# A change to a kernel

A Trainium2 kernel in raw Bass. Each change is traced through the code before it is run; then its result is given, and at the end why.

## The inputs

From the reference program:

~~~python
D_MODEL = 1024
BATCH = 1
SEQ = 512
DEPTH = 1
CHUNK = 64
CONV_CH = 512
CONV_WIDTH = 31
N_HEADS = 8
HEAD_DIM = 64
N_KV = 2
ATTN_W = N_HEADS * HEAD_DIM
IDX_HEADS = 8
IDX_DIM = 32
TOPK_MAX = 256
Q_BLOCK = 128
REL_BUCKETS = 32
REL_MAX_DIST = 128
N_GROUPS = 4
EXPERTS_PER_GROUP = 8
N_EXPERTS = N_GROUPS * EXPERTS_PER_GROUP
EXPERT_FF = 256
TOP_IN_GROUP = 2
EPS = 1e-6
SPLITS = (2 * CONV_CH, ATTN_W, N_KV * HEAD_DIM, N_KV * HEAD_DIM,
          IDX_HEADS * IDX_DIM, IDX_DIM, IDX_HEADS, D_MODEL, D_MODEL)
IN_COLS = 2 * CONV_CH + ATTN_W + 2 * N_KV * HEAD_DIM + IDX_HEADS * IDX_DIM + IDX_DIM + IDX_HEADS + 2 * D_MODEL
kernel_name = "hybrid_conv_dsa_hmoe_block"
_drawn_inputs = setup_inputs
def setup_inputs(seed: int = 0) -> dict:
    key = jax.random.key(seed)
    ks = jax.random.split(key, 24)
    nrm = lambda k, shape, scale: jax.random.normal(k, shape, jnp.float32) * scale
    D = D_MODEL
    return {
        "x": nrm(ks[0], (BATCH, SEQ, D), 1.0),
        "g_mix": 1.0 + nrm(ks[1], (DEPTH, D), 0.01),
        "w_in": nrm(ks[2], (DEPTH, D, IN_COLS), D ** -0.5),
        "conv_w": nrm(ks[3], (DEPTH, CONV_WIDTH, CONV_CH), CONV_WIDTH ** -0.5),
        "conv_b": nrm(ks[4], (DEPTH, CONV_CH), 0.01),
        "conv_ln_g": 1.0 + nrm(ks[5], (DEPTH, CONV_CH), 0.01),
        "conv_ln_b": nrm(ks[6], (DEPTH, CONV_CH), 0.01),
        "w_conv_out": nrm(ks[7], (DEPTH, CONV_CH, D), CONV_CH ** -0.5),
        "w_attn_out": nrm(ks[8], (DEPTH, ATTN_W, D), ATTN_W ** -0.5),
        "w_out": nrm(ks[9], (DEPTH, D, D), D ** -0.5),
        "rel_bias": nrm(ks[10], (REL_BUCKETS, N_HEADS), 0.5),
        "g_ffn": 1.0 + nrm(ks[11], (DEPTH, D), 0.01),
        "w_group_router": nrm(ks[12], (DEPTH, D, N_GROUPS), D ** -0.5),
        "b_group_router": nrm(ks[13], (DEPTH, N_GROUPS), 0.01),
        "w_expert_router": nrm(ks[14], (DEPTH, N_GROUPS, D, EXPERTS_PER_GROUP), D ** -0.5),
        "b_expert_router": nrm(ks[15], (DEPTH, N_GROUPS, EXPERTS_PER_GROUP), 0.01),
        "w_e_gate": nrm(ks[16], (DEPTH, N_EXPERTS, D, EXPERT_FF), D ** -0.5),
        "w_e_up": nrm(ks[17], (DEPTH, N_EXPERTS, D, EXPERT_FF), D ** -0.5),
        "w_e_down": nrm(ks[18], (DEPTH, N_EXPERTS, EXPERT_FF, D), EXPERT_FF ** -0.5),
        "g_final": 1.0 + nrm(ks[19], (D,), 0.01),
    }
def setup_inputs(seed=0):
    import zlib
    import numpy as np
    out = dict(_drawn_inputs(seed))
    spreads = {}
    factors = {'conv_ln_g': 16.42,
     'conv_ln_b': 15.753,
     'b_group_router': 23.119,
     'b_expert_router': 15.564,
     'g_final': 32.144,
     'g_mix': 3.13,
     'conv_b': 2.685,
     'g_ffn': 5.189}
    for name, (base, spread) in spreads.items():
        noise = np.random.default_rng([zlib.crc32(name.encode()), seed]).standard_normal(out[name].shape)
        drawn = base * np.exp(spread * noise) if base else spread * noise
        out[name] = __import__('jax').numpy.asarray(drawn.astype(out[name].dtype))
    for name, factor in factors.items():
        out[name] = (out[name] * factor).astype(out[name].dtype)
    return out
~~~

## The kernel

This version passes the check below. Parts that the changes do not touch are left out, as marked.

~~~python
from contextlib import ExitStack
import numpy as np
import concourse.bass as bass
from concourse import mybir
F32 = mybir.dt.float32
BF16 = mybir.dt.bfloat16
I32 = mybir.dt.int32
U32 = mybir.dt.uint32
ALU = mybir.AluOpType
ACT = mybir.ActivationFunctionType
AX = mybir.AxisListType.X
P = 128
BANK = 512
NEG = -3.0e38
MASKED = -1.0e30
EPS = 1e-6
CHUNK = 64
HEAD_DIM = 64
TOPK = 128
BIG_ROW = 4096
BUCKET_STARTS = [0, 1, 2, 3, 4, 5, 6, 7, 8, 12, 16, 23, 32, 46, 64, 91]
def bucket_runs(lowest, highest):
    ends = [s - 1 for s in BUCKET_STARTS[1:]] + [1 << 20]
    runs = []
    for k in range(15, -1, -1):
        runs.append((-ends[k], -max(BUCKET_STARTS[k], 1), 16 + k))
    for k in range(16):
        runs.append((BUCKET_STARTS[k], ends[k], k))
    clipped = [(max(a, lowest), min(b, highest), k) for a, b, k in runs]
    return [(a, b, k) for a, b, k in clipped if a <= b]
def spread(ap, axis, n):
    shape = list(ap.shape)
    shape.insert(axis, n)
    return ap.unsqueeze(axis).to_broadcast(shape)
def build(nc, x, g_mix, w_in, conv_w, conv_b, conv_ln_g, conv_ln_b, w_conv_out, w_attn_out, w_out,
          rel_bias, g_ffn, w_gr, b_gr, w_er, b_er, w_e_gate, w_e_up, w_e_down, g_final, out):
    _, T, D = x.shape
    TB = T // P
    KD = D // P
    C = conv_w.shape[2]
    CC = C // P
    TAPS = conv_w.shape[1]
    PAD = TAPS - 1
    H = rel_bias.shape[1]
    NG, EG = w_er.shape[1], w_er.shape[3]
    NE = NG * EG
    FF = w_e_gate.shape[3]
    SLOTS = 64
    PAIRS = NE // 2
    MAXT = 32
    assert PAIRS + (2 * T - PAIRS) // SLOTS < MAXT
    IH, ID = 8, 32
    LW = NG + NE
    GROUP = 4
    QI0 = 2 * C + H * HEAD_DIM + 2 * P
    KI0 = QI0 + IH * ID
    GATE0 = KI0 + ID + IH
    NSMALL = ID + IH
    h2_dram = nc.dram_tensor("h2_rows", (T, D), F32).ap()
    y_dram = nc.dram_tensor("expert_rows", (2 * T, D), F32).ap()
    bias_dram = nc.dram_tensor("bias_by_distance", (H, P, 640), F32).ap()
    with ExitStack() as ctx:
        def sb(name, shape, dt=F32):
            return ctx.enter_context(nc.sbuf_tensor(name, shape, dt))
        def sem(name):
            return ctx.enter_context(nc.semaphore(name))
        bank = [ctx.enter_context(nc.psum_tensor(f"bank{i}", [P, BANK], F32)) for i in range(8)]
        REG = 2 * 3 * 2048
# ... lines 69 to 89 left out
        gates = sb("gates", [P, 2 * KD, T])
        gA, gB = gates[:, 0:KD, :], gates[:, KD:2 * KD, :]
        h2row = gates[:, KD:2 * KD, :].rearrange("p k n -> p (k n)").rearrange("p (b n) -> p b n", b=TB)
        gflat = gates[:, :, :].rearrange("p k n -> p (k n)")
        xg = gflat[:, 0:1024]
        xTs = gflat[:, 1024:2048].rearrange("p (k n) -> p k n", k=KD)
        hid = gflat[:, 2048:2304]
        sil = gflat[:, 2304:2560]
        hidT = gflat[:, 2560:2816].rearrange("p (j n) -> p j n", j=2)
        ys = gflat[:, 2816:3840]
        yrow = gflat[:, 4096:8192].rearrange("p (u n) -> p u n", u=4)
        conv_buf = sb("conv_buf", [P, 2 * CC, T])
        yv, sT = conv_buf[:, 0:CC, :], conv_buf[:, CC:2 * CC, :]
        h2T = conv_buf
        qT = sb("qT", [P, CC, T])
        g_bc = qT[:, :, :].rearrange("p k n -> p (k n)").rearrange("p (u n) -> p u n", u=2)
        qiT = sb("qiT", [P, 2, T])
        kiT = sb("kiT", [P, T])
        vrow = sb("v_rows", [P, TB, P])
        glu = sb("glu", [P, CC, PAD + T])
        oT = glu[:, :, 0:T]
        sig = sb("sig", [P, 2, T])
        score = sb("score", [P, T])
        work = sb("work", [P, T])
        vT, wiT = work, score[0:IH, :]
        mask = sb("mask", [P, 1280])
        MOFF = [0, 128, 384, 768]
# ... lines 117 to 119 left out
        before = sb("before", [P, P], BF16)
# ... lines 121 to 125 left out
        mhalf = sb("mhalf", [P, 1])
# ... lines 127 to 146 left out
        def piece(words):
            cut[0] += words
            return gluf[:, cut[0] - words:cut[0]]
# ... lines 150 to 174 left out
        ohv = mask[:, 256:768].bitcast(BF16).rearrange("p (c u n) -> p c u n", c=2 * TB, u=2)
        inv = sb("inv", [P, MAXT])
        dst = sb("dst", [P, MAXT])
        dsti = sb("dsti", [P, MAXT], I32)
        toki = sb("toki", [P, MAXT], I32)
        sidx = sb("sidx", [P, MAXT], U32)
        gidx = sb("gidx", [P, MAXT], U32)
        carrier = sb("carrier", [P, 3])
        gi1 = sb("gi1", [P, 1], U32)
        si1 = sb("si1", [P, 1], U32)
        wts = sb("wts", [P, 2, TB])
        ld_x = [sem(f"ld_x{b}") for b in range(TB)]
        ld_rows = sem("ld_rows")
        ld_gmix = sem("ld_gmix")
        ld_relb = sem("ld_relb")
        ld_win = [sem("ld_win0"), sem("ld_win1")]
# ... lines 191 to 195 left out
        ld_gbc = sem("ld_gbc")
        st_bias = sem("st_bias")
        ld_bias = sem("ld_bias")
        st_h2 = sem("st_h2")
        ld_gu = [sem("ld_gu0"), sem("ld_gu1")]
        ld_dn = [sem("ld_dn0"), sem("ld_dn1")]
        gather_done = sem("gather_done")
        scatter_done = sem("scatter_done")
        ld_y = [sem("ld_y0"), sem("ld_y1")]
        st_out = sem("st_out")
        names = """consts_ready ss_done var_ready rstd_ready h_ready cv_mm xt_mm xt_ev g_ready proj_mm proj_ev
            glu_done conv_step vt_mm vt_ev ix_mm ix_relu ix_acc mask_ready conv_ready ln_mm yc_ready sq_ready
            lnvar_ready lnrstd_ready z_ready silu_ready co_mm co_ev bm_ready qk_mm lg_done nm_ready ex_done
            p_ready pt_mm pt_ev pv_mm ot_ev ao_mm ao_ev merged wo_mm wo_ev h2_ready x2_mm x2_ev wr_ready
            rt_mm rt_ev exp_in exp_out m_ready rank_mm oh_ready tab_mm tab_ready gu_mm silu_g hid_ready
            hidT_mm hidT_ev y_mm yev_a yev_v xg_mm xtev_a xtev_v idx_copy y_add o_ready dve_chain pool_chain
            init_mem ys_free""".split()
        S = {n: sem(n) for n in names}
        block = ctx.enter_context(nc.Block())
        group_col = [g * GROUP * P for g in range(4)] + [GATE0 + g * GROUP * P for g in range(4)]
        attn = [(b, g) for b in range(TB) for g in range(2)]
        tiles_before = [sum(b2 + 1 for b2, _ in attn[:i]) for i in range(len(attn) + 1)]
        w_in2 = w_in[0].rearrange("(p k) n -> p k n", k=KD)
        @block.sync
        def _(sp):
            for b in range(TB):
                sp.dma_start(xr[:, b, :], x[0, b * P:(b + 1) * P, :]).then_inc(ld_x[b], 16)
            for g in range(8):
                if g >= 2:
                    sp.wait_ge(S["proj_mm"], GROUP * (g - 1) + (1 if g - 2 > 3 else 0))
                sp.dma_start(win[g % 2], w_in2[:, :, group_col[g]:group_col[g] + GROUP * P])\
                    .then_inc(ld_win[g % 2], 16)
# ... lines 228 to 234 left out
            sp.wait_ge(S["mask_ready"], TB - 1)
            sp.dma_start(bias, bass.AP(bias_dram.tensor, P - 1, [[640 - 1, P], [P * 640, H], [1, T]])).then_inc(ld_bias, 16)
            sp.wait_ge(S["qk_mm"], 4 * len(attn))
            sp.dma_start(g_bc[:, 0, :], g_ffn.to_broadcast([P, D])).then_inc(ld_gbc, 16)
            sp.dma_start(g_bc[:, 1, :], g_final.rearrange("(a n) -> a n", a=1).to_broadcast([P, D]))\
                .then_inc(ld_gbc, 16)
            sp.wait_ge(S["pv_mm"], len(attn))
            sp.dma_start(wout, w_out[0].rearrange("(k p) n -> p k n", p=P)).then_inc(ld_wout, 16)
            def load_pair(slot, pair):
                for e in range(2):
                    ex = pair * 2 + e
                    for m, w in enumerate((w_e_gate, w_e_up)):
                        sp.dma_start(w_gu[slot][:, e, m, :, :],
                                     w[0, bass.ds(ex, 1)].rearrange("a (p k) f -> p (a k) f", k=KD))\
                            .then_inc(ld_gu[slot], 16)
            def load_down(slot, pair):
                for e in range(2):
                    ex = pair * 2 + e
                    sp.dma_start(w_dn[slot][:, e, :, :],
                                 w_e_down[0, bass.ds(ex, 1)].rearrange("a (p j) n -> p (a j) n", j=2))\
                        .then_inc(ld_dn[slot], 16)
            sp.wait_ge(S["ao_mm"], KD)
            load_pair(0, 0)
            load_down(0, 0)
            sp.wait_ge(S["wo_mm"], 2 * TB)
            load_pair(1, 1)
            load_down(1, 1)
            for b in range(TB):
                sp.wait_ge(S["h2_ready"], b + 1)
                sp.dma_start(h2_dram[b * P:(b + 1) * P, :], h2row[:, b, :]).then_inc(st_h2, 16)
            sp.wait_ge(S["tab_ready"], 1)
            with sp.Fori(1, PAIRS // 2) as i:
                for slot in range(2):
                    used = sp.value_load(tab[0:1, bass.ds(2 * i - 1 + slot, 1)], min_val=1, max_val=MAXT)
                    sp.wait_ge(S["gu_mm"], used)
                    load_pair(slot, 2 * i + slot)
                    sp.wait_ge(S["y_mm"], 2 * used)
                    load_down(slot, 2 * i + slot)
            tiles = sp.value_load(tab[0:1, PAIRS:PAIRS + 1], min_val=PAIRS, max_val=MAXT - 1)
            sp.wait_ge(scatter_done, tiles * 16)
            for b in range(TB):
                if b >= 2:
                    sp.wait_ge(S["y_add"], 2 * (b - 1))
                for c in range(2):
                    sp.dma_start(yrow[:, 2 * (b % 2) + c, :], y_dram[c * T + b * P:c * T + (b + 1) * P, :])\
                        .then_inc(ld_y[b % 2], 16)
# ... lines 281 to 285 left out
        def _(pool):
            g = nc.gpsimd
            done = [0]
            def link(ins):
                done[0] += 1
                ins.then_inc(S["pool_chain"], 1)
                pool.wait_ge(S["pool_chain"], done[0])
            for name in ("proj_ev", "hid_ready", "hidT_mm", "hidT_ev", "yev_a", "yev_v", "ys_free"):
                pool.sem_inc(S[name], 1)
            g.memset(mhalf[:], -0.5)
            link(g.memset(ident[:], 0.0))
            link(g.affine_select(out=ident[:], in_=ident[:], compare_op=ALU.not_equal, fill=1.0, base=0,
                                 pattern=[[-1, P]], channel_multiplier=1))
            g.memset(ones[:], 1.0)
# ... lines 300 to 302 left out
            g.memset(ones_b[:], 1.0).then_inc(S["consts_ready"], 1)
            pool.wait_ge(S["consts_ready"], 1)
            for b in range(TB):
                pool.wait_ge(S["var_ready"], b + 1)
                g.tensor_tensor(rs[:, 0, b:b + 1], ss[:, 0, b:b + 1], mhalf[:], ALU.pow)\
                    .then_inc(S["rstd_ready"], 1)
# ... lines 309 to 313 left out
                   allow_small_or_imprecise_dtypes=True)
            g.iota(half32[:], pattern=[[0, PAIRS], [32, 2]], base=0, channel_multiplier=0,
                   allow_small_or_imprecise_dtypes=True)
            g.iota(rev[:], pattern=[[-1, EG]], base=EG, channel_multiplier=0, allow_small_or_imprecise_dtypes=True)
            link(g.memset(mask[:, 0:P], 0.0))
            g.memset(mask[0:CHUNK, CHUNK:P], MASKED).then_inc(S["consts_ready"], 1)
            pool.wait_ge(S["lnvar_ready"], 1)
            g.tensor_tensor(work[:], score[:], mhalf[:].to_broadcast([P, T]), ALU.pow).then_inc(S["lnrstd_ready"], 1)
            pool.wait_ge(ld_bias, 16)
            pool.wait_ge(S["consts_ready"], 2)
            for i, (b, gr) in enumerate(attn):
                n = P * (b + 1)
                if b and gr == 0:
                    pool.wait_ge(S["mask_ready"], b)
                for r in range(4):
                    at_ = 4 * i + r
                    if at_ >= 2:
                        pool.wait_ge(S["lg_done"], at_ - 1)
                    m0 = T - n
                    g.tensor_tensor(bm[:, at_ % 2, 0:n], bias[:, 4 * gr + r, m0:T], mask[:, MOFF[b]:MOFF[b] + n],
                                    ALU.add).then_inc(S["bm_ready"], 1)
            for b in range(TB):
                pool.wait_ge(S["var_ready"], TB + b + 1)
                g.tensor_tensor(rs[:, 1, b:b + 1], ss[:, 1, b:b + 1], mhalf[:], ALU.pow)\
                    .then_inc(S["rstd_ready"], 1)
            pool.wait_ge(S["merged"], KD)
            pool.wait_ge(S["wo_mm"], 2 * TB)
            g.memset(xg, 0.0).then_inc(S["init_mem"], 1)
            pool.wait_ge(S["init_mem"], 1)
            pool.wait_ge(st_h2, 16 * TB)
            pool.wait_ge(S["tab_ready"], 2)
            def hold(n, free=None):
                ins = g.tensor_tensor(carrier[:, n:n + 1], mhalf[:], mhalf[:], ALU.add)
                if free is not None:
                    ins.then_inc(free, 1)
            last_token = pool.to_reg(T - 1)
            last_row = pool.to_reg(2 * T - 1)
            def gather(t):
                g.tensor_copy(gi1[:], gidx[:, bass.ds(t, 1)]).then_inc(S["idx_copy"], 1)
                pool.wait_ge(S["idx_copy"], 2 * t + 1)
                g.indirect_dma_start(out=xg, out_offset=None, in_=h2_dram,
                                     in_offset=bass.IndirectOffsetOnAxis(ap=gi1[:], axis=0),
                                     bounds_check=last_token, oob_is_err=False).then_inc(gather_done, 16)
            tiles = pool.value_load(tab[0:1, PAIRS:PAIRS + 1], min_val=PAIRS, max_val=MAXT - 1)
            gather(0)
            with pool.Fori(0, tiles) as t:
                pool.wait_ge(S["xg_mm"], 2 * t + 2)
                pool.wait_ge(gather_done, 16 * t + 16)
                g.tensor_copy(si1[:], sidx[:, bass.ds(t, 1)]).then_inc(S["idx_copy"], 1)
                g.tensor_copy(gi1[:], gidx[:, bass.ds(t + 1, 1)]).then_inc(S["idx_copy"], 1)
                pool.wait_ge(S["idx_copy"], 2 * t + 3)
                hold(0)
                g.indirect_dma_start(out=xg, out_offset=None, in_=h2_dram,
                                     in_offset=bass.IndirectOffsetOnAxis(ap=gi1[:], axis=0),
                                     bounds_check=last_token, oob_is_err=False).then_inc(gather_done, 16)
                pool.wait_ge(S["yev_a"], t + 2)
                pool.wait_ge(S["yev_v"], t + 2)
                hold(1)
                g.indirect_dma_start(out=y_dram, out_offset=bass.IndirectOffsetOnAxis(ap=si1[:], axis=0),
                                     in_=ys, in_offset=None,
                                     bounds_check=last_row, oob_is_err=False).then_inc(scatter_done, 16)
                pool.wait_ge(scatter_done, 16 * t + 16)
                hold(2, S["ys_free"])
            pool.wait_ge(gather_done, tiles * 16 + 16)
            for b in range(TB):
                pool.wait_ge(S["var_ready"], 2 * TB + b + 1)
                g.tensor_tensor(rs[:, 2, b:b + 1], ss[:, 2, b:b + 1], mhalf[:], ALU.pow)\
                    .then_inc(S["rstd_ready"], 1)
        @block.tensor
        def _(pe):
# ... lines 384 to 391 left out
            def transpose_rows(rows, ready, mm_sem, ev_sem, n0):
                for b in range(TB):
                    pe.wait_ge(ready, n0 + b + 1)
                    view = rows[:, b, :].rearrange("p (q k) -> p k q", k=KD)
                    for kh in range(2):
                        n = 2 * b + kh
                        if n >= 2:
                            pe.wait_ge(ev_sem, n - 1)
                        for kk in range(4):
                            last = tr(bank[6 + n % 2][:, kk * P:(kk + 1) * P], view[:, 4 * kh + kk, :], ident[:])
                        last.then_inc(mm_sem, 1)
            transpose_rows(hrow, S["h_ready"], S["xt_mm"], S["xt_ev"], 0)
            pe.wait_ge(S["xt_ev"], 2 * TB)
            def project(j, parity, w):
                pe.wait_ge(S["proj_ev"], j + 1)
                m = w.shape[2]
                for k in range(KD):
                    last = mm(bank[parity][0:m, :], w[:, k, :], hT[:, k, :], start=(k == 0), stop=(k == KD - 1))
                last.then_inc(S["proj_mm"], 1)
            pe.wait_ge(S["proj_ev"], 2)
            with pe.Fori(0, 2) as i:
                for slot in range(2):
# ... lines 414 to 417 left out
            project(16, 0, wsm)
            pe.wait_ge(S["proj_ev"], 19)
            for b in range(TB):
                last = tr(bank[7][:, b * IH:(b + 1) * IH], wiT[:, b * P:(b + 1) * P], ident[0:IH, 0:IH])
# ... lines 422 to 458 left out
            def logits(i):
                b, gr = attn[i]
                n = P * (b + 1)
                for r in range(4):
                    h = 4 * gr + r
                    lo = HEAD_DIM * (h % 2)
                    if i:
                        pe.wait_ge(S["lg_done"], 4 * (i - 1) + r + 1)
                    mm(bank[2 + r][:, 0:n], qT[lo:lo + HEAD_DIM, h // 2, b * P:(b + 1) * P],
                       kT[lo:lo + HEAD_DIM, gr, 0:n], start=True, stop=True).then_inc(S["qk_mm"], 1)
# ... lines 469 to 502 left out
            for m in range(2 * TB):
# ... lines 504 to 506 left out
                for k in range(KD):
                    if m == 0:
                        pe.wait_ge(S["merged"], k + 1)
                    last = mm(bank[2 + m % 4][:], gA[:, k, b * P:(b + 1) * P], wout[:, k, hf * BANK:(hf + 1) * BANK],
                              start=(k == 0), stop=(k == KD - 1))
                last.then_inc(S["wo_mm"], 1)
            transpose_rows(h2row, S["h2_ready"], S["x2_mm"], S["x2_ev"], 0)
            pe.wait_ge(S["wr_ready"], 1)
# ... lines 515 to 530 left out
            for cc in range(2 * TB):
                for hf in range(2):
                    last = mm(bank[4][64 * hf:64 * hf + 64, 0:2 * MAXT], ohlo[:, cc, :],
                              ohv[:, cc, :, hf * MAXT:(hf + 1) * MAXT], start=(cc == 0), stop=(cc == 2 * TB - 1))
            last.then_inc(S["tab_mm"], 1)
            def transpose_tile(t):
                pe.wait_ge(gather_done, 16 * t + 16)
                view = xg.rearrange("p (q k) -> p k q", k=KD)
                for kh in range(2):
                    for kk in range(4):
                        last = tr(bank[6 + kh][:, kk * P:(kk + 1) * P], view[:, 4 * kh + kk, :], ident[:])
                    last.then_inc(S["xg_mm"], 1)
            pe.wait_ge(S["x2_ev"], 2 * TB)
            transpose_tile(0)
            with pe.Fori(0, PAIRS // 2) as i:
                for slot in range(2):
                    first = pe.value_load(tab[0:1, bass.ds(2 * i + slot, 1)], min_val=0, max_val=MAXT - 1)
                    end = pe.value_load(tab[0:1, bass.ds(2 * i + (slot + 1), 1)], min_val=1, max_val=MAXT - 1)
                    with pe.Fori(first, end) as t:
                        pe.wait_ge(ld_gu[slot], 64 * i + 64)
                        pe.wait_ge(S["xtev_a"], t + 1)
                        pe.wait_ge(S["xtev_v"], t + 1)
                        pe.wait_ge(S["hid_ready"], t + 1)
                        for k in range(KD):
                            for e in range(2):
# ... lines 556 to 558 left out
                        transpose_tile(t + 1)
                        pe.wait_ge(S["hid_ready"], t + 2)
                        pe.wait_ge(S["hidT_ev"], t + 1)
                        view = hid.rearrange("p (q j) -> p j q", j=2)
                        for j in range(2):
                            last = tr(bank[1][:, j * P:(j + 1) * P], view[:, j, :], ident[:])
                        last.then_inc(S["hidT_mm"], 1)
                        pe.wait_ge(S["hidT_ev"], t + 2)
                        pe.wait_ge(S["yev_a"], t + 1)
                        pe.wait_ge(S["yev_v"], t + 1)
                        pe.wait_ge(ld_dn[slot], 32 * i + 32)
                        for n in range(2):
# ... lines 571 to 577 left out
        def _(act):
# ... lines 579 to 599 left out
            for j in range(4):
                act.wait_ge(S["proj_mm"], j + 1)
                a(glu[:, j, PAD:PAD + T], bank[j % 2][:], ACT.Copy).then_inc(S["proj_ev"], 1)
            for c in range(4):
                act.wait_ge(S["proj_mm"], 5 + c)
                if c >= 2:
                    act.wait_ge(S["glu_done"], c - 1)
                a(sig[:, c % 2, :], bank[c % 2][:], ACT.Sigmoid).then_inc(S["proj_ev"], 1)
            for j in range(4):
                act.wait_ge(S["proj_mm"], 9 + j)
                a(qT[:, j, :], bank[j % 2][:], ACT.Copy, scale=HEAD_DIM ** -0.5).then_inc(S["proj_ev"], 1)
            act.wait_ge(S["proj_mm"], 13)
            for gr in range(2):
                for lo in range(2):
                    last = a(kT[64 * lo:64 * lo + 64, gr, :], bank[0][64 * gr:64 * gr + 64, :], ACT.Copy)
            last.then_inc(S["proj_ev"], 1)
            act.wait_ge(S["proj_mm"], 14)
            a(vT[:], bank[1][:], ACT.Copy).then_inc(S["proj_ev"], 1)
            for j in range(2):
                act.wait_ge(S["proj_mm"], 15 + j)
                a(qiT[:, j, :], bank[j][:], ACT.Copy).then_inc(S["proj_ev"], 1)
            act.wait_ge(S["proj_mm"], 17)
            for i in range(4):
                a(kiT[32 * i:32 * i + 32, :], bank[0][0:ID, :], ACT.Copy)
            a(wiT, bank[0][ID:ID + IH, :], ACT.Copy).then_inc(S["proj_ev"], 1)
            act.wait_ge(S["vt_mm"], 1)
            a(wi[:, :, :].rearrange("p b h -> p (b h)"), bank[7][:, 0:TB * IH], ACT.Copy,
              scale=float(ID * IH) ** -0.5).then_inc(S["vt_ev"], 1)
            act.wait_ge(S["vt_mm"], 2)
            a(vrow[:, :, :].rearrange("p b n -> p (b n)"), bank[6][:], ACT.Copy).then_inc(S["vt_ev"], 1)
            act.wait_ge(S["xt_mm"], 2 * TB)
            for b in range(1, TB):
# ... lines 632 to 637 left out
            with act.Fori(0, 2) as i:
                for q in range(8):
                    act.wait_ge(S["proj_mm"], 8 * i + (18 + q))
                    a(gflat[:, bass.ds((8 * i + q) * T, T)], bank[(q + 1) % 2][:], ACT.Sigmoid)\
                        .then_inc(S["proj_ev"], 1)
            for c in range(CC):
                act.wait_ge(S["yc_ready"], c + 1)
                a(sT[:, c, :], yv[:, c, :], ACT.Square).then_inc(S["sq_ready"], 1)
            for c in range(CC):
                act.wait_ge(S["z_ready"], c + 1)
                a(sT[:, c, :], yv[:, c, :], ACT.Silu, scale=cv[:, c, TAPS + 1:TAPS + 2],
                  bias=cv[:, c, TAPS + 2:TAPS + 3]).then_inc(S["silu_ready"], 1)
            def exps(i):
                n = P * (attn[i][0] + 1)
                act.wait_ge(S["nm_ready"], i + 1)
                for r in range(4):
                    last = a(prob[i % 2][:, r, 0:n], prob[i % 2][:, r, 0:n], ACT.Exp, bias=nm[:, i % 2, r:r + 1],
                             accum_out=sm[:, i % 2, r:r + 1])
                last.then_inc(S["ex_done"], 1)
            exps(0)
            for i, (b, gr) in enumerate(attn):
# ... lines 659 to 672 left out
            for n in range(2 * TB):
                act.wait_ge(S["x2_mm"], n + 1)
                b, kh = n // 2, n % 2
                a(h2T[:, 4 * kh:4 * kh + 4, b * P:(b + 1) * P],
                  bank[6 + n % 2][:].rearrange("p (k n) -> p k n", k=4), ACT.Copy).then_inc(S["x2_ev"], 1)
            act.wait_ge(S["rt_mm"], 1)
            a(lgT, bank[0][0:LW, :], ACT.Copy).then_inc(S["rt_ev"], 1)
            act.wait_ge(S["exp_in"], 1)
            a(gw[:, 1, :, 0:NG], gw[:, 0, :, 0:NG], ACT.Exp).then_inc(S["exp_out"], 1)
            act.wait_ge(S["exp_in"], 2)
            a(gs[:, 8, :], gs[:, 7, :], ACT.Exp).then_inc(S["exp_out"], 1)
            act.wait_ge(S["tab_ready"], 1)
            act.wait_ge(S["wo_mm"], 2 * TB)
            def rows_T(t):
                act.wait_ge(S["xg_mm"], 2 * t + 1)
                a(xTs[:, 0:4, :].rearrange("p k n -> p (k n)"), bank[6][:], ACT.Copy).then_inc(S["xtev_a"], 1)
            tiles = act.value_load(tab[0:1, PAIRS:PAIRS + 1], min_val=PAIRS, max_val=MAXT - 1)
            rows_T(0)
            with act.Fori(0, tiles) as t:
                act.wait_ge(S["gu_mm"], t + 1)
                act.wait_ge(S["hid_ready"], t + 1)
                a(sil, bank[0][:, 0:FF], ACT.Silu).then_inc(S["silu_g"], 1)
                rows_T(t + 1)
                act.wait_ge(S["y_mm"], 2 * t + 2)
                act.wait_ge(S["ys_free"], t + 1)
                a(ys[:, BANK:2 * BANK], bank[3][:], ACT.Copy).then_inc(S["yev_a"], 1)
            for b in range(TB):
                act.wait_ge(S["y_add"], 2 * b + 2)
                a(conv_buf[:, 2 * b:2 * b + 2, :].rearrange("p k n -> p (k n)"), xr[:, b, :], ACT.Square,
                  accum_out=ss[:, 2, b:b + 1]).then_inc(S["ss_done"], 1)
        @block.vector
        def _(dve):
            v = nc.vector
            done = [0]
            def link(ins):
                done[0] += 1
                ins.then_inc(S["dve_chain"], 1)
                dve.wait_ge(S["dve_chain"], done[0])
            def mean_square(which, b):
                dve.wait_ge(S["ss_done"], TB * which + b + 1)
                v.tensor_scalar(ss[:, which, b:b + 1], ss[:, which, b:b + 1], 1.0 / D, EPS, ALU.mult, ALU.add)\
                    .then_inc(S["var_ready"], 1)
                dve.wait_ge(S["rstd_ready"], TB * which + b + 1)
            dve.wait_ge(ld_gmix, 16)
            def hT_out(n):
                dve.wait_ge(S["xt_mm"], n + 1)
                b, kh = n // 2, n % 2
                v.tensor_tensor(hT[:, 4 * kh:4 * kh + 4, b * P:(b + 1) * P],
                                bank[6 + n % 2][:].rearrange("p (k n) -> p k n", k=4),
                                spread(gmix[:, 4 * kh:4 * kh + 4], 2, P), ALU.mult).then_inc(S["xt_ev"], 1)
# ... lines 723 to 736 left out
            for c in range(CC):
                dve.wait_ge(S["proj_ev"], 7 + c)
                v.tensor_tensor(glu[:, c, PAD:PAD + T], glu[:, c, PAD:PAD + T], sig[:, c % 2, :], ALU.mult)\
                    .then_inc(S["glu_done"], 1)
            dve.wait_ge(S["glu_done"], CC)
            TAPU = 3
            for c0 in range(0, CC, 2):
                base = c0 // 2 * 2 * TAPS
                for c in (c0, c0 + 1):
                    v.tensor_scalar(yv[:, c, :], glu[:, c, 0:T], cv[:, c, 0:1], cv[:, c, TAPS:TAPS + 1],
                                    ALU.mult, ALU.add).then_inc(S["conv_step"], 1)
                with dve.Fori(0, (TAPS - 1) // TAPU) as i:
                    for u in range(TAPU):
                        for c in (c0, c0 + 1):
                            dve.wait_ge(S["conv_step"], i * (2 * TAPU) + (base + 2 * u + (c - c0) + 1))
                            v.scalar_tensor_tensor(yv[:, c, :], glu[:, c, bass.ds(i * TAPU + (u + 1), T)],
                                                   cv[:, c, bass.ds(i * TAPU + (u + 1), 1)], yv[:, c, :],
                                                   ALU.mult, ALU.add).then_inc(S["conv_step"], 1)
            dve.wait_ge(S["conv_step"], CC * TAPS)
            link(v.memset(m8[:], 0.0))
# ... lines 757 to 780 left out
            for c in range(CC):
                v.scalar_tensor_tensor(yv[:, c, :], bank[6][:], -1.0 / C, yv[:, c, :], ALU.mult, ALU.add)\
                    .then_inc(S["yc_ready"], 1)
            dve.wait_ge(S["ln_mm"], 2)
            dve.wait_ge(S["mask_ready"], TB - 1)
            v.tensor_scalar(score[:], bank[7][:], 1.0 / C, EPS, ALU.mult, ALU.add).then_inc(S["lnvar_ready"], 1)
            dve.wait_ge(S["lnrstd_ready"], 1)
            for c in range(CC):
                v.tensor_tensor(yv[:, c, :], yv[:, c, :], work[:], ALU.mult).then_inc(S["z_ready"], 1)
            for n in range(KD):
                dve.wait_ge(S["co_mm"], n + 1)
                v.tensor_tensor(gA[:, n, :], gA[:, n, :], bank[n % 2][:], ALU.mult).then_inc(S["co_ev"], 1)
            def logits_out(i):
                n = P * (attn[i][0] + 1)
                if i >= 2:
                    dve.wait_ge(S["pt_mm"], tiles_before[i - 1])
                for r in range(4):
                    dve.wait_ge(S["qk_mm"], 4 * i + r + 1)
                    dve.wait_ge(S["bm_ready"], 4 * i + r + 1)
                    v.tensor_tensor_reduce(out=prob[i % 2][:, r, 0:n], in0=bank[2 + r][:, 0:n],
                                           in1=bm[:, r % 2, 0:n], scale=1.0, scalar=NEG, op0=ALU.add, op1=ALU.max,
                                           accum_out=mx[:, i % 2, r:r + 1]).then_inc(S["lg_done"], 1)
                dve.wait_ge(S["lg_done"], 4 * i + 4)
                v.tensor_scalar(nm[:, i % 2, :], mx[:, i % 2, :], -1.0, None, ALU.mult).then_inc(S["nm_ready"], 1)
            def outputs_out(i):
                b, gr = attn[i]
                dve.wait_ge(S["pv_mm"], i + 1)
                v.tensor_copy(oT[:, 2 * gr:2 * gr + 2, b * P:(b + 1) * P],
                              bank[i % 2][:, 0:2 * P].rearrange("p (j n) -> p j n", j=2)).then_inc(S["ot_ev"], 1)
            logits_out(0)
            for i, (b, gr) in enumerate(attn):
                n = P * (b + 1)
                dve.wait_ge(S["ex_done"], i + 1)
                link(v.reciprocal(ri[:, i % 2, :], sm[:, i % 2, :]))
                for r in range(4):
# ... lines 816 to 823 left out
            for n in range(KD):
                dve.wait_ge(S["ao_mm"], n + 1)
                v.tensor_tensor(gB[:, n, :], gB[:, n, :], bank[n % 2][:], ALU.mult).then_inc(S["ao_ev"], 1)
                dve.wait_ge(S["ao_ev"], n + 1)
                v.tensor_tensor(gA[:, n, :], gA[:, n, :], gB[:, n, :], ALU.add).then_inc(S["merged"], 1)
            dve.wait_ge(ld_router, 64)
            v.tensor_copy(wr[:, :, 0:NG], wr_g[:])
# ... lines 831 to 835 left out
            def residual(b):
                for hf in range(2):
                    m = 2 * b + hf
                    dve.wait_ge(S["wo_mm"], m + 1)
                    v.tensor_tensor(xr[:, b, hf * BANK:(hf + 1) * BANK], xr[:, b, hf * BANK:(hf + 1) * BANK],
                                    bank[2 + m % 4][:], ALU.add).then_inc(S["wo_ev"], 1)
# ... lines 842 to 852 left out
            def first_max(val, d, mxo, eqw, one, n):
                link(v.tensor_reduce(mxo, val, AX, ALU.max))
                link(v.tensor_tensor(d, val, spread(mxo, 2, n), ALU.subtract))
                link(v.scalar_tensor_tensor(eqw, d, 0.0, spread(rev[:, EG - n:EG], 1, TB), ALU.is_equal, ALU.mult))
                link(v.tensor_reduce(gs[:, 0, :], eqw, AX, ALU.max))
                link(v.tensor_tensor(one, eqw, spread(gs[:, 0, :], 2, n), ALU.is_equal))
# ... lines 859 to 873 left out
            for b in range(1, TB):
                link(v.tensor_tensor(Mpre[:, b, :], Mpre[:, b - 1, :], Mb[:, b - 1, :], ALU.add))
            v.tensor_tensor(Mtot, Mpre[:, TB - 1, :], Mb[:, TB - 1, :], ALU.add).then_inc(S["m_ready"], 1)
            dve.wait_ge(S["exp_out"], 2)
            link(v.tensor_reduce(gs[:, 4, :], gw[:, 1, :, 0:NG], AX, ALU.add))
# ... lines 879 to 890 left out
            link(v.memset(tab[:, 0:1], 0))
            v.tensor_copy(tab[:, 1:PAIRS + 1], tend[:]).then_inc(S["tab_ready"], 1)
            link(v.tensor_tensor(nseg[:], tend[:], nseg[:], ALU.subtract))
            link(v.tensor_tensor(hib[:].rearrange("p (q e) -> p q e", e=2), spread(nseg[:], 2, 2),
# ... lines 895 to 913 left out
            link(v.tensor_copy(dst[:], bank[4][:, MAXT:2 * MAXT]))
            link(v.tensor_tensor(dst[:], bank[4][:, 0:MAXT], dst[:], ALU.add))
            link(v.tensor_scalar(dst[:], dst[:], -1.0, 0.0, ALU.add, ALU.max))
            link(v.tensor_copy(dsti[:], dst[:]))
            link(v.tensor_scalar(toki[:], dsti[:], T - 1, None, ALU.bitwise_and))
            link(v.tensor_tensor(sidx[:], dst[:], inv[:], ALU.add))
            v.tensor_tensor(gidx[:], toki[:], inv[:], ALU.add).then_inc(S["tab_ready"], 1)
            def rows_T(t):
                dve.wait_ge(S["xg_mm"], 2 * t + 2)
                v.tensor_copy(xTs[:, 4:8, :].rearrange("p k n -> p (k n)"), bank[7][:]).then_inc(S["xtev_v"], 1)
            dve.wait_ge(S["tab_ready"], 2)
            tiles = dve.value_load(tab[0:1, PAIRS:PAIRS + 1], min_val=PAIRS, max_val=MAXT - 1)
            rows_T(0)
            with dve.Fori(0, tiles) as t:
                dve.wait_ge(S["silu_g"], t + 1)
                dve.wait_ge(S["hidT_mm"], t + 1)
                v.tensor_tensor(hid, sil, bank[0][:, FF:2 * FF], ALU.mult).then_inc(S["hid_ready"], 1)
                rows_T(t + 1)
                dve.wait_ge(S["hidT_mm"], t + 2)
                v.tensor_copy(hidT[:, :, :].rearrange("p j n -> p (j n)"), bank[1][:, 0:2 * P])\
                    .then_inc(S["hidT_ev"], 1)
                dve.wait_ge(S["y_mm"], 2 * t + 1)
                dve.wait_ge(S["ys_free"], t + 1)
                v.tensor_copy(ys[:, 0:BANK], bank[2][:]).then_inc(S["yev_v"], 1)
            for b in range(TB):
                dve.wait_ge(ld_y[b % 2], 32 * (b // 2) + 32)
                for c in range(2):
                    v.scalar_tensor_tensor(xr[:, b, :], yrow[:, 2 * (b % 2) + c, :], wts[:, c, b:b + 1], xr[:, b, :],
                                           ALU.mult, ALU.add).then_inc(S["y_add"], 1)
                    dve.wait_ge(S["y_add"], 2 * b + c + 1)
            for b in range(TB):
# ... lines 945 to 947 left out
_INS = ["x", "g_mix", "w_in", "conv_w", "conv_b", "conv_ln_g", "conv_ln_b", "w_conv_out", "w_attn_out", "w_out",
        "rel_bias", "g_ffn", "w_group_router", "b_group_router", "w_expert_router", "b_expert_router",
        "w_e_gate", "w_e_up", "w_e_down", "g_final"]
def kernel(**inputs):
# ... lines 952 to 955 left out
    for name in _INS:
        a = np.ascontiguousarray(inputs[name])
        arrays[f"in_{name}"] = a
        args.append(nc.dram_tensor(f"in_{name}", a.shape, mybir.dt.from_np(a.dtype), kind="ExternalInput").ap())
    shape = tuple(inputs["x"].shape)
    args.append(nc.dram_tensor("out_0", shape, F32, kind="ExternalOutput").ap())
# ... lines 962 to 965 left out
~~~

## The check

Each version is built for the chip and then run in the instruction-level simulator with its race detector on. The run must end, and the outputs must be finite and agree with the reference within bounds. A version can fail by a data race, a semaphore race, a deadlock, NaN or inf, wrong values, a read of memory that it has not written, or a refusal by the build. The simulator fills memory that was never written with NaN and refuses most reads of bytes that still belong to an earlier tile.

## Change 1, to the kernel above

~~~diff
--- before.py
+++ after.py
@@ -47,6 +47,7 @@
     FF = w_e_gate.shape[3]
     SLOTS = 64
     PAIRS = NE // 2
+    RING = 4
     MAXT = 32
     assert PAIRS + (2 * T - PAIRS) // SLOTS < MAXT
     IH, ID = 8, 32
@@ -96,11 +97,12 @@
         hid = gflat[:, 2048:2304]
         sil = gflat[:, 2304:2560]
         hidT = gflat[:, 2560:2816].rearrange("p (j n) -> p j n", j=2)
-        ys = gflat[:, 2816:3840]
-        yrow = gflat[:, 4096:8192].rearrange("p (u n) -> p u n", u=4)
+        ring = gflat[:, 4096:8192].rearrange("p (u n) -> p u n", u=RING)
+        yrow = ring
         conv_buf = sb("conv_buf", [P, 2 * CC, T])
         yv, sT = conv_buf[:, 0:CC, :], conv_buf[:, CC:2 * CC, :]
         h2T = conv_buf
+        ys = conv_buf[:, 0:4, :].rearrange("p (u k) n -> p u (k n)", u=2)
         qT = sb("qT", [P, CC, T])
         g_bc = qT[:, :, :].rearrange("p k n -> p (k n)").rearrange("p (u n) -> p u n", u=2)
         qiT = sb("qiT", [P, 2, T])
@@ -178,10 +180,10 @@
         dsti = sb("dsti", [P, MAXT], I32)
         toki = sb("toki", [P, MAXT], I32)
         sidx = sb("sidx", [P, MAXT], U32)
-        gidx = sb("gidx", [P, MAXT], U32)
-        carrier = sb("carrier", [P, 3])
-        gi1 = sb("gi1", [P, 1], U32)
-        si1 = sb("si1", [P, 1], U32)
+        gidx = sb("gidx", [P, MAXT + RING + 1], U32)
+        carrier = sb("carrier", [P, 5])
+        gi1 = sb("gi1", [P, RING], U32)
+        si1 = sb("si1", [P, 2], U32)
         wts = sb("wts", [P, 2, TB])
         ld_x = [sem(f"ld_x{b}") for b in range(TB)]
         ld_rows = sem("ld_rows")
@@ -199,17 +201,17 @@
         st_h2 = sem("st_h2")
         ld_gu = [sem("ld_gu0"), sem("ld_gu1")]
         ld_dn = [sem("ld_dn0"), sem("ld_dn1")]
-        gather_done = sem("gather_done")
-        scatter_done = sem("scatter_done")
+        gathered = [sem(f"gathered{u}") for u in range(RING)]
+        scattered = [sem("scattered0"), sem("scattered1")]
         ld_y = [sem("ld_y0"), sem("ld_y1")]
         st_out = sem("st_out")
         names = """consts_ready ss_done var_ready rstd_ready h_ready cv_mm xt_mm xt_ev g_ready proj_mm proj_ev
             glu_done conv_step vt_mm vt_ev ix_mm ix_relu ix_acc mask_ready conv_ready ln_mm yc_ready sq_ready
-            lnvar_ready lnrstd_ready z_ready silu_ready co_mm co_ev bm_ready qk_mm lg_done nm_ready ex_done
+            lnvar_ready lnstd_ready z_ready silu_ready co_mm co_ev bm_ready qk_mm lg_done nm_ready ex_done
             p_ready pt_mm pt_ev pv_mm ot_ev ao_mm ao_ev merged wo_mm wo_ev h2_ready x2_mm x2_ev wr_ready
             rt_mm rt_ev exp_in exp_out m_ready rank_mm oh_ready tab_mm tab_ready gu_mm silu_g hid_ready
             hidT_mm hidT_ev y_mm yev_a yev_v xg_mm xtev_a xtev_v idx_copy y_add o_ready dve_chain pool_chain
-            init_mem ys_free""".split()
+            init_mem ys_free xg_ready sidx_copy""".split()
         S = {n: sem(n) for n in names}
         block = ctx.enter_context(nc.Block())
         group_col = [g * GROUP * P for g in range(4)] + [GATE0 + g * GROUP * P for g in range(4)]
@@ -271,7 +273,8 @@
                     sp.wait_ge(S["y_mm"], 2 * used)
                     load_down(slot, 2 * i + slot)
             tiles = sp.value_load(tab[0:1, PAIRS:PAIRS + 1], min_val=PAIRS, max_val=MAXT - 1)
-            sp.wait_ge(scatter_done, tiles * 16)
+            for n in range(2):
+                sp.wait_ge(scattered[n], ((tiles + (1 - n)) // 2) * 16)
             for b in range(TB):
                 if b >= 2:
                     sp.wait_ge(S["y_add"], 2 * (b - 1))
@@ -290,7 +293,7 @@
                 done[0] += 1
                 ins.then_inc(S["pool_chain"], 1)
                 pool.wait_ge(S["pool_chain"], done[0])
-            for name in ("proj_ev", "hid_ready", "hidT_mm", "hidT_ev", "yev_a", "yev_v", "ys_free"):
+            for name in ("proj_ev", "hid_ready", "hidT_mm", "hidT_ev", "yev_a", "yev_v", "ys_free", "ys_free"):
                 pool.sem_inc(S[name], 1)
             g.memset(mhalf[:], -0.5)
             link(g.memset(ident[:], 0.0))
@@ -317,8 +320,6 @@
             g.iota(rev[:], pattern=[[-1, EG]], base=EG, channel_multiplier=0, allow_small_or_imprecise_dtypes=True)
             link(g.memset(mask[:, 0:P], 0.0))
             g.memset(mask[0:CHUNK, CHUNK:P], MASKED).then_inc(S["consts_ready"], 1)
-            pool.wait_ge(S["lnvar_ready"], 1)
-            g.tensor_tensor(work[:], score[:], mhalf[:].to_broadcast([P, T]), ALU.pow).then_inc(S["lnrstd_ready"], 1)
             pool.wait_ge(ld_bias, 16)
             pool.wait_ge(S["consts_ready"], 2)
             for i, (b, gr) in enumerate(attn):
@@ -338,7 +339,7 @@
                     .then_inc(S["rstd_ready"], 1)
             pool.wait_ge(S["merged"], KD)
             pool.wait_ge(S["wo_mm"], 2 * TB)
-            g.memset(xg, 0.0).then_inc(S["init_mem"], 1)
+            g.memset(ring, 0.0).then_inc(S["init_mem"], 1)
             pool.wait_ge(S["init_mem"], 1)
             pool.wait_ge(st_h2, 16 * TB)
             pool.wait_ge(S["tab_ready"], 2)
@@ -348,33 +349,49 @@
                     ins.then_inc(free, 1)
             last_token = pool.to_reg(T - 1)
             last_row = pool.to_reg(2 * T - 1)
-            def gather(t):
-                g.tensor_copy(gi1[:], gidx[:, bass.ds(t, 1)]).then_inc(S["idx_copy"], 1)
-                pool.wait_ge(S["idx_copy"], 2 * t + 1)
-                g.indirect_dma_start(out=xg, out_offset=None, in_=h2_dram,
-                                     in_offset=bass.IndirectOffsetOnAxis(ap=gi1[:], axis=0),
-                                     bounds_check=last_token, oob_is_err=False).then_inc(gather_done, 16)
+            def gather(t, u):
+                g.tensor_copy(gi1[:, u:u + 1], gidx[:, bass.ds(t, 1)] if not isinstance(t, int) else gidx[:, t:t + 1])\
+                    .then_inc(S["idx_copy"], 1)
+                pool.wait_ge(S["idx_copy"], t + 1)
+                hold(0)
+                g.indirect_dma_start(out=ring[:, u, :], out_offset=None, in_=h2_dram,
+                                     in_offset=bass.IndirectOffsetOnAxis(ap=gi1[:, u:u + 1], axis=0),
+                                     bounds_check=last_token, oob_is_err=False).then_inc(gathered[u], 16)
             tiles = pool.value_load(tab[0:1, PAIRS:PAIRS + 1], min_val=PAIRS, max_val=MAXT - 1)
-            gather(0)
-            with pool.Fori(0, tiles) as t:
-                pool.wait_ge(S["xg_mm"], 2 * t + 2)
-                pool.wait_ge(gather_done, 16 * t + 16)
-                g.tensor_copy(si1[:], sidx[:, bass.ds(t, 1)]).then_inc(S["idx_copy"], 1)
-                g.tensor_copy(gi1[:], gidx[:, bass.ds(t + 1, 1)]).then_inc(S["idx_copy"], 1)
-                pool.wait_ge(S["idx_copy"], 2 * t + 3)
-                hold(0)
-                g.indirect_dma_start(out=xg, out_offset=None, in_=h2_dram,
-                                     in_offset=bass.IndirectOffsetOnAxis(ap=gi1[:], axis=0),
-                                     bounds_check=last_token, oob_is_err=False).then_inc(gather_done, 16)
-                pool.wait_ge(S["yev_a"], t + 2)
-                pool.wait_ge(S["yev_v"], t + 2)
-                hold(1)
-                g.indirect_dma_start(out=y_dram, out_offset=bass.IndirectOffsetOnAxis(ap=si1[:], axis=0),
-                                     in_=ys, in_offset=None,
-                                     bounds_check=last_row, oob_is_err=False).then_inc(scatter_done, 16)
-                pool.wait_ge(scatter_done, 16 * t + 16)
-                hold(2, S["ys_free"])
-            pool.wait_ge(gather_done, tiles * 16 + 16)
+            for u in range(RING):
+                gather(u, u)
+            pool.wait_ge(gathered[0], 16)
+            g.tensor_copy(xg, ring[:, 0, :]).then_inc(S["xg_ready"], 1)
+            pool.wait_ge(S["xg_ready"], 1)
+            gather(RING, 0)
+            with pool.Fori(0, MAXT // RING) as i:
+                for q in range(RING):
+                    t = RING * i + q
+                    u = (q + 1) % RING
+                    with pool.If(t < tiles):
+                        pool.wait_ge(gathered[u], 16 * i + (16 if u else 32))
+                        pool.wait_ge(S["xg_mm"], 2 * t + 2)
+                        hold(3)
+                        g.tensor_copy(xg, ring[:, u, :]).then_inc(S["xg_ready"], 1)
+                        pool.wait_ge(S["xg_ready"], t + 2)
+                        hold(4)
+                        gather(t + (RING + 1), u)
+                        g.tensor_copy(si1[:, q % 2:q % 2 + 1], sidx[:, bass.ds(t, 1)]).then_inc(S["sidx_copy"], 1)
+                        pool.wait_ge(S["sidx_copy"], t + 1)
+                        pool.wait_ge(S["yev_a"], t + 2)
+                        pool.wait_ge(S["yev_v"], t + 2)
+                        hold(1)
+                        g.indirect_dma_start(out=y_dram,
+                                             out_offset=bass.IndirectOffsetOnAxis(ap=si1[:, q % 2:q % 2 + 1], axis=0),
+                                             in_=ys[:, q % 2, :], in_offset=None,
+                                             bounds_check=last_row, oob_is_err=False).then_inc(scattered[q % 2], 16)
+                        if q:
+                            pool.wait_ge(scattered[(q - 1) % 2], 32 * i + 16 * ((q + 1) // 2))
+                            hold(2, S["ys_free"])
+                        else:
+                            with pool.If(i > 0):
+                                pool.wait_ge(scattered[1], 32 * i)
+                                hold(2, S["ys_free"])
             for b in range(TB):
                 pool.wait_ge(S["var_ready"], 2 * TB + b + 1)
                 g.tensor_tensor(rs[:, 2, b:b + 1], ss[:, 2, b:b + 1], mhalf[:], ALU.pow)\
@@ -534,7 +551,7 @@
                               ohv[:, cc, :, hf * MAXT:(hf + 1) * MAXT], start=(cc == 0), stop=(cc == 2 * TB - 1))
             last.then_inc(S["tab_mm"], 1)
             def transpose_tile(t):
-                pe.wait_ge(gather_done, 16 * t + 16)
+                pe.wait_ge(S["xg_ready"], t + 1)
                 view = xg.rearrange("p (q k) -> p k q", k=KD)
                 for kh in range(2):
                     for kk in range(4):
@@ -643,6 +660,8 @@
             for c in range(CC):
                 act.wait_ge(S["yc_ready"], c + 1)
                 a(sT[:, c, :], yv[:, c, :], ACT.Square).then_inc(S["sq_ready"], 1)
+            act.wait_ge(S["lnvar_ready"], 1)
+            a(work[:], score[:], ACT.Sqrt).then_inc(S["lnstd_ready"], 1)
             for c in range(CC):
                 act.wait_ge(S["z_ready"], c + 1)
                 a(sT[:, c, :], yv[:, c, :], ACT.Silu, scale=cv[:, c, TAPS + 1:TAPS + 2],
@@ -695,7 +714,7 @@
                 rows_T(t + 1)
                 act.wait_ge(S["y_mm"], 2 * t + 2)
                 act.wait_ge(S["ys_free"], t + 1)
-                a(ys[:, BANK:2 * BANK], bank[3][:], ACT.Copy).then_inc(S["yev_a"], 1)
+                a(ys[:, t % 2, BANK:2 * BANK], bank[3][:], ACT.Copy).then_inc(S["yev_a"], 1)
             for b in range(TB):
                 act.wait_ge(S["y_add"], 2 * b + 2)
                 a(conv_buf[:, 2 * b:2 * b + 2, :].rearrange("p k n -> p (k n)"), xr[:, b, :], ACT.Square,
@@ -784,7 +803,12 @@
             dve.wait_ge(S["ln_mm"], 2)
             dve.wait_ge(S["mask_ready"], TB - 1)
             v.tensor_scalar(score[:], bank[7][:], 1.0 / C, EPS, ALU.mult, ALU.add).then_inc(S["lnvar_ready"], 1)
-            dve.wait_ge(S["lnrstd_ready"], 1)
+            dve.wait_ge(S["lnstd_ready"], 1)
+            link(v.reciprocal(work[:], work[:]))
+            link(v.tensor_tensor(score[:], score[:], work[:], ALU.mult))
+            link(v.tensor_tensor(score[:], score[:], work[:], ALU.mult))
+            link(v.tensor_scalar(score[:], score[:], -0.5, 1.5, ALU.mult, ALU.add))
+            link(v.tensor_tensor(work[:], score[:], work[:], ALU.mult))
             for c in range(CC):
                 v.tensor_tensor(yv[:, c, :], yv[:, c, :], work[:], ALU.mult).then_inc(S["z_ready"], 1)
             for n in range(KD):
@@ -917,7 +941,8 @@
             link(v.tensor_copy(dsti[:], dst[:]))
             link(v.tensor_scalar(toki[:], dsti[:], T - 1, None, ALU.bitwise_and))
             link(v.tensor_tensor(sidx[:], dst[:], inv[:], ALU.add))
-            v.tensor_tensor(gidx[:], toki[:], inv[:], ALU.add).then_inc(S["tab_ready"], 1)
+            link(v.memset(gidx[:, MAXT:MAXT + RING + 1], BIG_ROW))
+            v.tensor_tensor(gidx[:, 0:MAXT], toki[:], inv[:], ALU.add).then_inc(S["tab_ready"], 1)
             def rows_T(t):
                 dve.wait_ge(S["xg_mm"], 2 * t + 2)
                 v.tensor_copy(xTs[:, 4:8, :].rearrange("p k n -> p (k n)"), bank[7][:]).then_inc(S["xtev_v"], 1)
@@ -934,7 +959,7 @@
                     .then_inc(S["hidT_ev"], 1)
                 dve.wait_ge(S["y_mm"], 2 * t + 1)
                 dve.wait_ge(S["ys_free"], t + 1)
-                v.tensor_copy(ys[:, 0:BANK], bank[2][:]).then_inc(S["yev_v"], 1)
+                v.tensor_copy(ys[:, t % 2, 0:BANK], bank[2][:]).then_inc(S["yev_v"], 1)
             for b in range(TB):
                 dve.wait_ge(ld_y[b % 2], 32 * (b // 2) + 32)
                 for c in range(2):
~~~

### Trace

1. The diff, hunk by hunk:
   - `RING = 4` is added.
   - `ring` and `yrow` both name `gflat[:, 4096:8192]`. `ys` moves from `gflat[:, 2816:3840]` to two halves of `conv_buf[:, 0:4, :]`.
   - `gidx` grows to 37 columns, `carrier` to 5, `gi1` to 4 and `si1` to 2.
   - `gathered[0..3]` and `scattered[0..1]` replace one semaphore each. `lnstd_ready`, `xg_ready` and `sidx_copy` are new, and `ys_free` is pre-incremented twice.
   - SP waits on both `scattered` semaphores before the `yrow` loads.
   - The Pool `pow` for the layer norm goes. ACT `Sqrt` and five DVE operations replace it on `work` and `score`.
   - The Pool initial memset goes from `xg` to `ring`.
   - The gather loop is rewritten with `If`, a copy from ring to `xg`, and alternating scatters. The closing `gather_done` wait goes.
   - PE waits on `xg_ready`. ACT and DVE write `ys[:, t % 2, ...]`. DVE fills the `gidx` tail.

2. Sizes. `gates` has 2*8*512 = 8192 words, so `ring` is its upper half, four slots of 1024. `conv_buf[:, 0:4, :]` has 2048 words and gives two `ys` slots of 1024. Growth outside the aliases is 5+2+3+1 = 11 words per partition, 44 bytes, so no space sum is needed.

3. Layer norm. DVE writes `score` and increments `lnvar_ready`. ACT waits for 1, writes `work` and increments `lnstd_ready`, on which DVE waits. The steps give r = 1/sqrt(v), then v·r·r, then 1.5 − 0.5·v·r², then times r: one Newton step for v^-0.5. Each carries `link`, so each same-engine read waits on its writer. EPS keeps v positive. The ACT Squares before it need `yc_ready`, issued earlier by DVE, so no cycle forms. This part closes.

4. Index copies. `gather(0..3)` make `idx_copy` 1 to 4, and `gather(RING, 0)` makes it 5. In the loop `gather(t+5)` waits for t+6: at t=0 for 6, the sixth copy. The largest column is 31+5 = 36, inside 37. Columns 32 to 36 hold `BIG_ROW` before `tab_ready` 2, through `link` and the later increment. This holds.

5. Ring counts. At t=0, u=1 waits for 16, the first gather in slot 1. At t=3, u=0 waits for 32, the second in slot 0 (tile 4). At t=4, i=1, u=1 waits for 32, which is tile 5. Each `gathered[u]` has one DMA in flight, since the next is issued only after this wait and the copy to `xg`. `gi1[:, u]` is rewritten only after its gather landed.

6. Can `xg` be overwritten while PE transposes it? Pool waits `xg_mm` 2t+2, which is both halves of tile t, before copying tile t+1. PE then waits `xg_ready` t+2. Before the loop, the first copy follows `wo_mm` 8, so `gA` has been read. This closes.

7. Scatter counts. At t=1 Pool waits `scattered[0]` >= 16 and frees a slot. At t=2 it waits `scattered[1]` >= 16, at t=3 `scattered[0]` >= 32, and at t=4 `scattered[1]` >= 32. `ys_free` starts at 2 and is 3 after t=1, which is what ACT and DVE need at t=2. At t=4 they need 5, which t=3 supplies. With 23 tiles SP waits for 12*16 and 11*16, matching 12 even and 11 odd tiles. No deadlock shows here.

8. `ys` in `conv_buf`. It shares bytes with `h2T`, whose last printed writer is ACT at `x2_ev`. The router matmuls precede the expert matmuls on PE, and `ys` is written only after `y_mm`. The final ACT Squares write `conv_buf` after `y_add`, hence after `ld_y` and SP's scatter waits. This closes, though the router lines are partly left out.

9. Who else owns the ring bytes when they are cleared? `h2row` is `gates[:, KD:2*KD, :]`, words 4096 to 8191, exactly `ring`. The old memset cleared words 0 to 1023 in `gA`, for which `wo_mm` 8 was enough. The new Pool order is: `var_ready` waits and `pow` for b = 0..3, `merged` 8, `wo_mm` 8, `g.memset(ring, 0.0)`, its own `init_mem`, and only then `pool.wait_ge(st_h2, 16 * TB)`.

10. Does an earlier wait imply that `h2row` is finished? SP waits `h2_ready` b+1 and then reads `h2row[:, b, :]` by DMA into `h2_dram`. PE reads the same rows in `transpose_rows(h2row, S["h2_ready"], ...)`. The DVE lines that write `h2row` are left out, but this is the second norm, which uses the `rs[:, 1, b]` that Pool produces. For b=3 Pool increments `rstd_ready` and goes on. `merged` and `wo_mm` are already met, because the residual behind that variance needed `wo_mm` 8. So the 4096-word memset starts with no wait on `h2_ready`, `x2_mm` or `st_h2`.

11. Against block 3, the DVE write after `rstd_ready` and the memset have no edge between them in either direction. Against the DMA store, `st_h2` is waited for only after the memset, and nothing makes SP wait for `init_mem`. PE's transposes have the same gap. The Trainium skill's overview says engines run in parallel and synchronize only through semaphores. Depending on timing, zeros may also reach `h2_dram` or the router, but the unordered access exists on every schedule.

12. Remaining place: the end of the ring. After the last tile up to four prefetches, `gather(tiles+1)` to `gather(tiles+4)`, have no wait, since the wait after the loop was removed. SP loads `yrow`, the same bytes, after the `scattered` waits alone. Their indices may all be out of range so that no row moves. This is a second, later place to check.

13. Weighing: the semaphore counts, ring slots and Newton step hold. The first fault met is the ring memset over live `h2row`, unordered against the DVE write, the SP store and the PE transposes. It precedes the expert loop and any output comparison. The late prefetches against `yrow` rank second. Wrong values could follow, but the race detector should report the memset first. The forecast is a data race.

Verdict before the run: it fails with a data race (chance of passing: 3 in 100).

### Result

The version failed with a data race.

~~~text
RaceCondition: Single-core race (core 0)
WRITE(gates) without proper synchronization with prior op READ(gates) that updates st_h2 to 16, but this WRITE only waited on st_h2 >= 0. The prior op is SDMA packets on HWDGE queue of SP (qSPDynamicHW) engines 0,1,2,3,4,5,6,7,8,9,10,11,12,13,14,15 (#31 on engine 0).
Prior Instruction I-99 :  SP DMACopy wait:S[h2_ready]>=1 out=[dt.float32@h2_rows_set:[[1024, 128], [1, 1024]]] in=[dt.float32@gates_set+4096:[[8192, 128], [1, 1024]]] queue=qSPDynamicHW mode=Copy oob_is_err=True cce_op=AluOpType.bypass single_packet=False ant_dge_precooked=True  update:S[st_h2]+=16
Current Instruction I-349 :  PL Memset wait:S[wo_mm]>=8 out=[dt.float32@gates_set+4096:[[8192, 128], [1, 4096]]] mode=Const constant=0  update:S[init_mem]++1
~~~

## Trying a fix

Steps 9 to 11 found it: the message pairs Pool's `Memset`, holding only `wo_mm` >= 8, with SP's I-99 store of `h2row` from `gates` offset 4096. The clear must follow `st_h2` and `x2_mm`. Step 12's gathers get a wait on SP before the `yrow` loads too.

~~~diff
--- before.py
+++ after.py
@@ -276,4 +276,6 @@
             for n in range(2):
                 sp.wait_ge(scattered[n], ((tiles + (1 - n)) // 2) * 16)
+            for u in range(RING):
+                sp.wait_ge(gathered[u], ((tiles + (2 * RING - u)) // RING) * 16)
             for b in range(TB):
                 if b >= 2:
@@ -340,8 +342,9 @@
             pool.wait_ge(S["merged"], KD)
             pool.wait_ge(S["wo_mm"], 2 * TB)
+            pool.wait_ge(st_h2, 16 * TB)
+            pool.wait_ge(S["x2_mm"], 2 * TB)
+            pool.wait_ge(S["tab_ready"], 2)
             g.memset(ring, 0.0).then_inc(S["init_mem"], 1)
             pool.wait_ge(S["init_mem"], 1)
-            pool.wait_ge(st_h2, 16 * TB)
-            pool.wait_ge(S["tab_ready"], 2)
             def hold(n, free=None):
                 ins = g.tensor_tensor(carrier[:, n:n + 1], mhalf[:], mhalf[:], ALU.add)
~~~

`st_h2` 64 and `x2_mm` 8 cover the stores, the transposes and, through `h2_ready`, the DVE writes. Gathers 0 to tiles+4 put (tiles+8-u)//4 in slot u; for 23 tiles that is 7, 7, 7, 7, in total 28. SP's waits also follow every copy out of the ring. No cycle appears. The remaining risk is the expert loop, which the first fault hid, above all two scatters in flight into `y_dram`. A pass is likelier than not. Chance of passing: 76 in 100.

The patched version passed the check.

The run confirms that the clear placed after the stores removes the reported race; the version was not run on a chip. The patch cures the fault and keeps the ring. It gives up the clear's overlap with the stores and DVE's table work. SP's `gathered` waits add a wait of their own for the tail gathers; no run tested the `x2_mm` wait alone. The forecast's DVE part, "through `h2_ready`", rests on left-out lines.

## Why change 1 failed

A wait protects only what its semaphore counts or what is ordered before its increments. `wo_mm` counts matmuls that read `gA`; it says nothing about a DMA that reads `h2row`. Before the change the clear touched words 0 to 1023, in `gA`, and `wo_mm` at 8 covered those readers. The Trainium skill's page "DMA: Bandwidth & Descriptors" adds that a DMA is complete only at its full semaphore count. A chip could store zeros in `h2_dram` (not run).

The trace in hindsight. Steps 9 to 11 decided it; the result confirms the memset against the SP store. The gaps against PE's transposes and the DVE write are not named by the message, and the DVE part rests on left-out lines.

Step 4, "The largest column is 31+5 = 36": false. `tiles` is at most 31 and `t < tiles`, so t is at most 30 and the column 35. Step 12, "after the `scattered` waits alone": true for blocks 0 and 1; blocks 2 and 3 also wait for `y_add`.

The run stopped at the first fault, so it does not test the place that step 12 describes. The patched version orders gathers `tiles`+1 to `tiles`+4 before the `yrow` loads. Whether they move any row hangs on left-out index lines.

To carry over. When a buffer is moved onto bytes that another tensor still owns, check its initialising write as well as its steady use: every earlier read and write of the old tensor, DMA stores included, must be ordered before that first write.
